# Earlier start of the second feed-forward product's preparation, with activation squares moved to the scalar engine and new issue-order edges

A Trainium2 kernel in Tile, reviewed for correctness before it was run.

## The reference

~~~python
import math
import jax, jax.numpy as jnp
from jax import lax
import numpy as np
D_MODEL = 1024
BATCH = 1
SEQ = 512
DEPTH = 1
ATT_HEADS = 8
ATT_HEAD_DIM = 64
IDX_HEADS = 8
IDX_DIM = 64
TOPK_MAX = 256
Q_BLOCK = 128
ML_HEADS = 4
ML_HEAD_DIM = 128
ML_CHUNK = 64
CONV_WIDTH = 4
D_FF = 4 * D_MODEL
PLE_DIM = 256
ROPE_THETA = 10000.0
LN_EPS = 1e-5
DEEPNORM_ALPHA = (2.0 * DEPTH) ** 0.25
DEEPNORM_BETA = (8.0 * DEPTH) ** -0.25
IDX_W_SCALE = (IDX_HEADS ** -0.5) * (IDX_DIM ** -0.5)
ATT_W = ATT_HEADS * ATT_HEAD_DIM
IDX_QW = IDX_HEADS * IDX_DIM
ML_W = ML_HEADS * ML_HEAD_DIM
SPLIT_SPEC = (
    ('att_q', ATT_W), ('att_k', ATT_HEAD_DIM), ('att_v', ATT_HEAD_DIM),
    ('idx_q', IDX_QW), ('idx_k', IDX_DIM), ('idx_w', IDX_HEADS),
    ('ml_q', ML_W), ('ml_k', ML_W), ('ml_v', ML_W),
    ('ml_i', ML_HEADS), ('ml_f', ML_HEADS), ('ml_o', ML_W),
    ('gate_a', D_MODEL), ('gate_b', D_MODEL),
)
SPLIT_NAMES = tuple(n for n, _ in SPLIT_SPEC)
SPLIT_OFFSETS = tuple(int(o) for o in np.cumsum([w for _, w in SPLIT_SPEC])[:-1])
W_IN_COLS = sum(w for _, w in SPLIT_SPEC)
kernel_name = 'hybrid_dsa_mlstm_block'
def layer_norm(x, g, b):
    xf = x.astype(jnp.float32)
    mu = jnp.mean(xf, axis=-1, keepdims=True)
    var = jnp.mean(jnp.square(xf - mu), axis=-1, keepdims=True)
    y = (xf - mu) * lax.rsqrt(var + LN_EPS) * g.astype(jnp.float32) + b.astype(jnp.float32)
    return y.astype(x.dtype)
def rope_tables(positions, dim):
    inv_freq = 1.0 / (ROPE_THETA ** (jnp.arange(0, dim, 2, dtype=jnp.float32) / dim))
    ang = positions.astype(jnp.float32)[..., None] * inv_freq
    return jnp.cos(ang), jnp.sin(ang)
def apply_rope(x, cos, sin):
    xf = x.astype(jnp.float32)
    x1, x2 = jnp.split(xf, 2, axis=-1)
    c = cos[:, :, None, :]
    s = sin[:, :, None, :]
    return jnp.concatenate([x1 * c - x2 * s, x2 * c + x1 * s], axis=-1).astype(x.dtype)
def dsa_attention(q, k, v, qi, ki, wi):
    B, S = q.shape[0], q.shape[1]
    k_sel = min(TOPK_MAX, S // 4)
    nb = S // Q_BLOCK
    kv = jnp.concatenate([k, v], axis=-1)
    ki32 = ki.astype(jnp.float32)
    key_pos = jnp.arange(S)
    def to_blocks(a):
        return jnp.moveaxis(a.reshape((B, nb, Q_BLOCK) + a.shape[2:]), 1, 0)
    def block(args):
        qb, qib, wb, t0 = args
        tq = t0 + jnp.arange(Q_BLOCK)
        causal = key_pos[None, :] <= tq[:, None]
        logits = jnp.einsum('bthd,bsd->bths', qib.astype(jnp.float32), ki32)
        score = jnp.einsum('bths,bth->bts', jax.nn.relu(logits), wb.astype(jnp.float32) * IDX_W_SCALE)
        score = jnp.where(causal[None], score, -jnp.inf)
        _, idx = lax.top_k(score, k_sel)
        kvg = jax.vmap(lambda a, i: a[i])(kv, idx)
        kg, vg = jnp.split(kvg, 2, axis=-1)
        valid = idx <= tq[None, :, None]
        s = jnp.einsum('bthd,btkd->bthk', qb, kg).astype(jnp.float32) * (ATT_HEAD_DIM ** -0.5)
        s = jnp.where(valid[:, :, None, :], s, -jnp.inf)
        pr = jax.nn.softmax(s, axis=-1)
        return jnp.einsum('bthk,btkd->bthd', pr.astype(vg.dtype), vg)
    out = lax.map(block, (to_blocks(q), to_blocks(qi), to_blocks(wi), jnp.arange(nb) * Q_BLOCK))
    return jnp.moveaxis(out, 0, 1).reshape(B, S, ATT_W)
def causal_dwconv(x, w, b):
    C = x.shape[-1]
    y = lax.conv_general_dilated(x, w[:, None, :], window_strides=(1,), padding=[(CONV_WIDTH - 1, 0)],
                                 dimension_numbers=('NWC', 'WIO', 'NWC'), feature_group_count=C)
    return y + b
def mlstm(q, k, v, i_pre, f_pre):
    B, S, H, d = q.shape
    L = ML_CHUNK
    nc = S // L
    def chunks4(a):
        return a.astype(jnp.float32).reshape(B, nc, L, H, d).transpose(1, 0, 3, 2, 4)
    def chunks3(a):
        return a.astype(jnp.float32).reshape(B, nc, L, H).transpose(1, 0, 3, 2)
    log_f = jax.nn.log_sigmoid(f_pre.astype(jnp.float32))
    tril = jnp.tril(jnp.ones((L, L), dtype=bool))
    def step(carry, xs):
        C, n, m = carry
        qc, kc, vc, ic, lfc = xs
        b = jnp.cumsum(lfc, axis=-1)
        dmat = b[..., :, None] - b[..., None, :] + ic[..., None, :]
        dmat = jnp.where(tril, dmat, -jnp.inf)
        inter = b + m[..., None]
        m_row = jnp.maximum(jnp.max(dmat, axis=-1), inter)
        w_intra = jnp.exp(dmat - m_row[..., None])
        w_inter = jnp.exp(inter - m_row)
        s = jnp.einsum('bhld,bhsd->bhls', qc, kc) * w_intra
        num = w_inter[..., None] * jnp.einsum('bhld,bhde->bhle', qc, C) + jnp.einsum('bhls,bhse->bhle', s, vc)
        den = w_inter * jnp.einsum('bhld,bhd->bhl', qc, n) + jnp.sum(s, axis=-1)
        h = num / jnp.maximum(jnp.abs(den), jnp.exp(-m_row))[..., None]
        b_last = b[..., -1]
        g = b_last[..., None] - b + ic
        m_new = jnp.maximum(b_last + m, jnp.max(g, axis=-1))
        w_k = jnp.exp(g - m_new[..., None])
        decay = jnp.exp(b_last + m - m_new)
        C = decay[..., None, None] * C + jnp.einsum('bhs,bhsd,bhse->bhde', w_k, kc, vc)
        n = decay[..., None] * n + jnp.einsum('bhs,bhsd->bhd', w_k, kc)
        return (C, n, m_new), h
    init = (jnp.zeros((B, H, d, d), jnp.float32), jnp.zeros((B, H, d), jnp.float32), jnp.zeros((B, H), jnp.float32))
    _, hs = lax.scan(step, init, (chunks4(q), chunks4(k), chunks4(v), chunks3(i_pre), chunks3(log_f)))
    return hs.transpose(1, 0, 3, 2, 4).reshape(B, S, H, d)
def head_norm(h, g):
    mu = jnp.mean(h, axis=-1, keepdims=True)
    var = jnp.mean(jnp.square(h - mu), axis=-1, keepdims=True)
    return (h - mu) * lax.rsqrt(var + LN_EPS) * g.astype(jnp.float32).reshape(ML_HEADS, ML_HEAD_DIM)
def setup_inputs(seed: int = 0) -> dict:
    key = jax.random.key(seed)
    ks = jax.random.split(key, 24)
    f32 = jnp.float32
    nrm = lambda k, shape, scale: jax.random.normal(k, shape, f32) * scale
    offsets = jax.random.randint(ks[2], (BATCH,), 0, 4096, dtype=jnp.int32)
    positions = offsets[:, None] + jnp.arange(SEQ, dtype=jnp.int32)[None, :]
    b_f = jnp.broadcast_to(jnp.linspace(3.0, 6.0, ML_HEADS, dtype=f32), (DEPTH, ML_HEADS))
    return {
        'x': nrm(ks[0], (BATCH, SEQ, D_MODEL), 1.0),
        'p': nrm(ks[1], (DEPTH, BATCH, SEQ, PLE_DIM), 1.0),
        'positions': positions,
        'w_in': nrm(ks[3], (DEPTH, D_MODEL, W_IN_COLS), D_MODEL ** -0.5),
        'conv_w': nrm(ks[4], (DEPTH, CONV_WIDTH, 2 * ML_W), CONV_WIDTH ** -0.5),
        'conv_b': nrm(ks[5], (DEPTH, 2 * ML_W), 0.01),
        'b_igate': nrm(ks[6], (DEPTH, ML_HEADS), 0.1),
        'b_fgate': b_f + nrm(ks[7], (DEPTH, ML_HEADS), 0.1),
        'ml_norm_g': 1.0 + nrm(ks[8], (DEPTH, ML_W), 0.02),
        'w_up_a': nrm(ks[9], (DEPTH, ATT_W, D_MODEL), ATT_W ** -0.5),
        'w_up_b': nrm(ks[10], (DEPTH, ML_W, D_MODEL), ML_W ** -0.5),
        'w_out': nrm(ks[11], (DEPTH, D_MODEL, D_MODEL), D_MODEL ** -0.5 * DEEPNORM_BETA),
        'ln1_g': 1.0 + nrm(ks[12], (DEPTH, D_MODEL), 0.02),
        'ln1_b': nrm(ks[13], (DEPTH, D_MODEL), 0.02),
        'w_ff1': nrm(ks[14], (DEPTH, D_MODEL, D_FF), D_MODEL ** -0.5),
        'w_ff2': nrm(ks[15], (DEPTH, D_FF, D_MODEL), D_FF ** -0.5 * DEEPNORM_BETA),
        'w_ple_gate': nrm(ks[16], (DEPTH, D_MODEL, D_MODEL), D_MODEL ** -0.5),
        'w_ple_proj': nrm(ks[17], (DEPTH, PLE_DIM, D_MODEL), PLE_DIM ** -0.5 * DEEPNORM_BETA),
        'ln2_g': 1.0 + nrm(ks[18], (DEPTH, D_MODEL), 0.02),
        'ln2_b': nrm(ks[19], (DEPTH, D_MODEL), 0.02),
    }
def reference(x, p, positions, w_in, conv_w, conv_b, b_igate, b_fgate, ml_norm_g, w_up_a, w_up_b, w_out,
              ln1_g, ln1_b, w_ff1, w_ff2, w_ple_gate, w_ple_proj, ln2_g, ln2_b):
    B, S, _ = x.shape
    cos_a, sin_a = rope_tables(positions, ATT_HEAD_DIM)
    cos_i, sin_i = rope_tables(positions, IDX_DIM)
    h = x
    for l in range(DEPTH):
        parts = dict(zip(SPLIT_NAMES, jnp.split(h @ w_in[l], SPLIT_OFFSETS, axis=-1)))
        q_a = apply_rope(parts['att_q'].reshape(B, S, ATT_HEADS, ATT_HEAD_DIM), cos_a, sin_a)
        k_a = apply_rope(parts['att_k'][:, :, None, :], cos_a, sin_a)[:, :, 0]
        q_i = apply_rope(parts['idx_q'].reshape(B, S, IDX_HEADS, IDX_DIM), cos_i, sin_i)
        k_i = apply_rope(parts['idx_k'][:, :, None, :], cos_i, sin_i)[:, :, 0]
        y_a = dsa_attention(q_a, k_a, parts['att_v'], q_i, k_i, parts['idx_w'])
        qk = jax.nn.silu(causal_dwconv(jnp.concatenate([parts['ml_q'], parts['ml_k']], axis=-1), conv_w[l], conv_b[l]))
        mq, mk = jnp.split(qk, 2, axis=-1)
        mq = mq.reshape(B, S, ML_HEADS, ML_HEAD_DIM)
        mk = mk.reshape(B, S, ML_HEADS, ML_HEAD_DIM) * (ML_HEAD_DIM ** -0.5)
        mv = parts['ml_v'].reshape(B, S, ML_HEADS, ML_HEAD_DIM)
        hm = mlstm(mq, mk, mv, parts['ml_i'] + b_igate[l], parts['ml_f'] + b_fgate[l])
        hm = head_norm(hm, ml_norm_g[l]).reshape(B, S, ML_W).astype(x.dtype)
        y_b = jax.nn.sigmoid(parts['ml_o']) * hm
        merged = jax.nn.sigmoid(parts['gate_a']) * (y_a @ w_up_a[l]) + jax.nn.sigmoid(parts['gate_b']) * (y_b @ w_up_b[l])
        h = layer_norm(DEEPNORM_ALPHA * h + merged @ w_out[l], ln1_g[l], ln1_b[l])
        ff = jnp.square(jax.nn.relu(h @ w_ff1[l])) @ w_ff2[l]
        r = DEEPNORM_ALPHA * h + ff
        r = r + jax.nn.sigmoid(r @ w_ple_gate[l]) * (p[l] @ w_ple_proj[l])
        h = layer_norm(r, ln2_g[l], ln2_b[l])
    return h
_drawn_inputs = setup_inputs
def setup_inputs(seed=0):
    import zlib
    import numpy as np
    out = dict(_drawn_inputs(seed))
    spreads = {}
    factors = {'conv_b': 8.0,
     'b_igate': 64.0,
     'ml_norm_g': 74.622,
     'ln1_g': 2.835,
     'ln2_g': 24.499,
     'ln2_b': 24.0,
     'ln1_b': 6.823,
     'w_up_a': 3.895}
    for name, (base, spread) in spreads.items():
        noise = np.random.default_rng([zlib.crc32(name.encode()), seed]).standard_normal(out[name].shape)
        drawn = base * np.exp(spread * noise) if base else spread * noise
        out[name] = __import__('jax').numpy.asarray(drawn.astype(out[name].dtype))
    for name, factor in factors.items():
        out[name] = (out[name] * factor).astype(out[name].dtype)
    return out
~~~

## The kernel before

This version passed the check below.

Parts that the change does not touch are left out, as marked.

~~~python
from contextlib import ExitStack
import concourse.bass as bass
import concourse.tile as tile
from concourse import mybir
from concourse._compat import with_exitstack
F32 = mybir.dt.float32
F32R = mybir.dt.float32r
I32 = mybir.dt.int32
AF = mybir.ActivationFunctionType
OP = mybir.AluOpType
PSUM = bass.MemoryType.PSUM
P = 128
S = 512
D = 1024
NT = S // P
KD = D // P
HEADS = 8
HD = 64
ML_H = 4
ML_D = 128
DFF = 4096
PLE = 256
TOPK = 128
ALPHA = 2.0 ** 0.25
EPS = 1e-5
IDX_W = (8 ** -0.5) * (64 ** -0.5)
NEG_CAUSAL = -3.0e38
NEG_TAKEN = -3.3e38
MASKED = -1.0e30
C_AQ, C_AK, C_AV, C_IQ, C_IK, C_IW = 0, 512, 576, 640, 1152, 1216
C_MQ, C_MK, C_MV, C_MI, C_MF, C_MO, C_GA, C_GB = 1224, 1736, 2248, 2760, 2764, 2768, 3280, 4304
PI_LO = 3.1415925
TWO_PI = 6.283185307179586
# ... lines 34 to 36 left out
MAGIC = 12582912.0
INV_FREQ = (
# ... lines 39 to 42 left out
def f(ap):
    return ap.bitcast(F32)
@with_exitstack
def block_kernel(ctx: ExitStack, tc: tile.TileContext, t, out):
    nc = tc.nc
    te, ve, se, ge, sy = nc.tensor, nc.vector, nc.scalar, nc.gpsimd, nc.sync
    x_d = t["x"][0]
    p_d = t["p"][0, 0]
    w_in = t["w_in"][0]
    out_d = out[0]
    def pool(name, bufs=1, **kw):
        return tc.alloc_tile_pool(name=name, bufs=bufs, **kw)
    def open_pool(name, side=None, space=None, reuse="tile"):
        kw = {}
        if side:
            kw["side"] = side
        if space:
            kw["space"] = space
        cm = tc.tile_pool(name=name, bufs=1, reuse_waits=reuse, **kw)
        p = cm.__enter__()
        return p, (lambda: cm.__exit__(None, None, None))
    ps_pool, close_ps = open_pool("ps", space=PSUM)
    def acc(name):
        return ps_pool.tile([P, 512], F32, tag="acc", bufs=3, name=name)
    def aux(name):
        return ps_pool.tile([P, 512], F32, tag="aux", bufs=1, name=name)
    def misc(name):
        return ps_pool.tile([P, 512], F32, tag="misc", bufs=4, name=name)
# ... lines 71 to 78 left out
    def gtile(name, dtype=F32R):
        return gpool.tile([P, 4, S], dtype, tag="g", bufs=4, name=name)
# ... lines 81 to 83 left out
    def raw_tile(shape, name):
        return rawpool.tile(shape, F32, tag="wr", bufs=3, name=name)
    def load_w(src, a, b, name, lo_eng=None, pl=None, bufs=3):
        pl = pl or wpool
        raw = raw_tile([P, a, b], name + "r")
        if isinstance(src, list):
            c = 0
            for s_ in src:
                sy.dma_start(raw[:, :, c:c + s_.shape[-1]], s_)
                c += s_.shape[-1]
        else:
            sy.dma_start(raw, src)
        hi = pl.tile([P, a, b], F32R, tag="wh", bufs=bufs, name=name + "h")
        lo = pl.tile([P, a, b], F32R, tag="wl", bufs=bufs, name=name + "l")
        se.copy(hi, raw)
        (lo_eng or ge).tensor_sub(lo, raw, f(hi))
        return hi, lo
    def chunked(src):
        return src.rearrange("(k p) c -> p k c", p=P)
    def mm3(ps, sh, sl, mh, ml, first, last, **kw):
        te.matmul(ps, sh, mh, start=first, stop=False, **kw)
        te.matmul(ps, sh, ml, start=False, stop=False, **kw)
        te.matmul(ps, sl, mh, start=False, stop=last, **kw)
    def transpose4(dst, src, k0):
        for k in range(4):
            te.transpose(dst[:, k * P:(k + 1) * P], src[:, (k0 + k) * P:(k0 + k + 1) * P], ident)
    ident = const.tile([P, P], F32, name="ident")
    ge.memset(ident, 1.0)
    ge.affine_select(out=ident, in_=ident, compare_op=OP.is_equal, fill=0.0, base=0,
                     pattern=[[-1, P]], channel_multiplier=1)
    bias0 = const.tile([P, P], F32, name="bias0")
    ge.memset(bias0, 0.0)
    ge.affine_select(out=bias0, in_=bias0, compare_op=OP.is_ge, fill=MASKED, base=0,
                     pattern=[[-1, P]], channel_multiplier=1)
    idle = aux("idle")
    for _ in range(14):
        te.transpose(idle[:, 0:P], ident, ident)
    mhalf = const.tile([P, 8], F32, name="mhalf")
    ve.memset(mhalf, -0.5)
    yaHL = ypool.tile([P, 8, S], F32R, tag="y", name="yaHL")
    yaH, yaL = yaHL[:, 0:4], yaHL[:, 4:8]
    xH = xpool.tile([P, KD, S], F32R, name="xH")
    xL = xpool.tile([P, KD, S], F32R, name="xL")
    xrs = big.tile([P, NT, D], F32, tag="big", bufs=1, name="xrs")
    def columns(kk, cols, name, lo_eng=None):
        rows = w_in[kk * 256:(kk + 1) * 256]
        return load_w([chunked(rows[:, c0:c0 + n]) for c0, n in cols], 2, sum(c[1] for c in cols), name + "w", lo_eng)
    def form_a(cols, name, lo_eng=None, first=0, bank=acc, early=()):
        width = sum(c[1] for c in cols)
        banks = {i: (aux if i == 0 else bank)(name + str(i)) for i in range(first, NT)}
        for kk in range(4):
            wh, wl = early[kk] if kk < len(early) else columns(kk, cols, name, lo_eng)
            for i in banks:
                for k in range(2):
                    kg = kk * 2 + k
                    mm3(banks[i][:, :width], xH[:, kg, i * P:(i + 1) * P], xL[:, kg, i * P:(i + 1) * P],
                        wh[:, k, :], wl[:, k, :], kg == 0, kg == KD - 1)
        return banks
    def take(i):
        xr = xrs[:, i]
# ... lines 144 to 151 left out
    take(0)
    early.append(columns(0, kv, "kv", None))
    take(1)
    take(2)
    take(3)
    def swapped(ap, n):
        a = ap.ap
        return bass.AP(tensor=ap.tensor, offset=ap.offset + 32, ap=[list(a[0]), [64, n], [-32, 2], [1, 32]])
    def rope(ps, i, n, dst, eng):
        t1 = att.tile([P, n, 2, 32], F32, tag="t1", bufs=1, name="t1")
        t2 = att.tile([P, n, 2, 32], F32, tag="t2", bufs=2, name="t2")
# ... lines 163 to 169 left out
    def stacks(src, n, name, tag, bufs):
        st = att.tile([P, n, P], F32R, tag=tag, bufs=bufs, name=name)
        for g in range(n // 4):
# ... lines 173 to 177 left out
            ve.tensor_sub(o[64:128], v[64:128], f(o[64:128]))
        return st
    kiH = att.tile([P, S], F32R, name="kiH")
    kiL = att.tile([P, S], F32R, name="kiL")
    kaH = att.tile([P, S], F32R, name="kaH")
    kaL = att.tile([P, S], F32R, name="kaL")
    vHL = att.tile([P, NT, P], F32R, name="vHL")
    vH0 = att.tile([P, NT, P], F32R, name="vH0")
    ge.memset(f(vH0), 0.0)
    wi = const.tile([P, NT, HEADS], F32, name="wi")
    b1 = form_a(kv, "kv", bank=misc, early=early)
    ifp = xpool.tile([P, NT, P], F32, tag="grow", name="ifp")
# ... lines 190 to 193 left out
    pos_i = const.tile([P, NT], I32, name="pos_i")
    sy.dma_start(pos_i, t["positions"][0].rearrange("(i p) -> p i", p=P))
    invf = const.tile([P, 32], F32, name="invf")
    sy.dma_start(invf, bass.AP(tensor=t["inv_freq"].tensor, offset=t["inv_freq"].offset, ap=[[0, P], [1, 32]]))
    cosd = const.tile([P, NT, 2, 32], F32, name="cosd")
    sind = const.tile([P, NT, 2, 32], F32, name="sind")
    pos_f = const.tile([P, NT], F32, name="pos_f")
    ve.tensor_copy(pos_f, pos_i)
    ang = att.tile([P, NT, 32], F32, tag="t1", bufs=1, name="ang")
    ve.tensor_mul(ang, pos_f[:, :, None].to_broadcast([P, NT, 32]), invf[:, None, :].to_broadcast([P, NT, 32]))
    for which in range(2):
        kq = att.tile([P, NT, 32], F32, tag="t2", bufs=2, name="kq")
        rr = att.tile([P, NT, 32], F32, tag="rl", bufs=2, name="rr")
        if which:
            ve.tensor_scalar(kq, ang, 1.0 / TWO_PI, 0.25, op0=OP.mult, op1=OP.add)
            ve.tensor_scalar(kq, kq, MAGIC, MAGIC, op0=OP.add, op1=OP.subtract)
        else:
            ve.tensor_scalar(kq, ang, 1.0 / TWO_PI, MAGIC, op0=OP.mult, op1=OP.add)
            ve.tensor_scalar(kq, kq, MAGIC, None, op0=OP.subtract)
# ... lines 213 to 222 left out
        if which:
            se.activation(cosd[:, :, 0, :], rr, AF.Sin)
            ve.tensor_copy(cosd[:, :, 1, :], cosd[:, :, 0, :])
        else:
            se.activation(sind[:, :, 1, :], rr, AF.Sin)
            ve.tensor_scalar(sind[:, :, 0, :], sind[:, :, 1, :], -1.0, None, op0=OP.mult)
    cw = const.tile([P, 4, 8], F32, name="cw")
    cb = const.tile([P, 8], F32, name="cb")
    cwr = att.tile([5, 1024], F32, tag="pr", bufs=3, name="cwr")
# ... lines 232 to 234 left out
    for c in range(8):
        te.transpose(pcw[:, c * 8:c * 8 + 5], cwr[:, c * P:(c + 1) * P], ident[:5, :5])
    pv = pcw[:, :64].rearrange("p (c j) -> p j c", j=8)
    ve.tensor_copy(cw, pv[:, 0:4, :])
    ve.tensor_copy(cb, pv[:, 4, :])
    for i in range(NT):
        ve.tensor_scalar(wi[:, i, :], b1[i][:, 192:200], IDX_W, None, op0=OP.mult)
        ps = misc("kp")
        for n, o in enumerate((128, 0)):
            k2 = att.tile([P, 1, 2, 64], F32, tag="k2", bufs=2, name="k2")
            rope(b1[i][:, o:o + 64], i, 1, k2, ve)
            te.transpose(ps[:, n * P:(n + 1) * P], k2.rearrange("p n a b -> p (n a b)"), ident)
        split(ps[:, 0:P], kiH[:, i * P:(i + 1) * P], kiL[:, i * P:(i + 1) * P])
        split(ps[:, P:2 * P], kaH[:, i * P:(i + 1) * P], kaL[:, i * P:(i + 1) * P])
        split(b1[i][:, 64:128], vHL[:, i, 0:64], vHL[:, i, 64:128])
        se.copy(vH0[:, i, 0:64], b1[i][:, 64:128])
    aqq = big.tile([P, 2, NT, S], F32, tag="big", bufs=1, name="aqq")
# ... lines 252 to 256 left out
    for i in range(1, NT):
# ... lines 258 to 261 left out
        sc = att.tile([P, n], F32, name=f"sc{i}")
        for h in range(HEADS):
            ps = misc("lg")
            te.matmul(ps[:, :n], st[:, h, :], kiH[:, :n], start=True, stop=False)
            te.matmul(ps[:, :n], st[:, h, :], kiL[:, :n], start=False, stop=True)
            rl = att.tile([P, S], F32, tag="rl", bufs=2, name="rl")[:, :n]
            se.activation(rl, ps[:, :n], AF.Relu)
            if h == 0:
                ve.tensor_scalar(sc, rl, wi[:, i, h:h + 1], None, op0=OP.mult)
            else:
                ve.scalar_tensor_tensor(sc, rl, wi[:, i, h:h + 1], sc, op0=OP.mult, op1=OP.add)
        ge.affine_select(out=sc[:, i * P:], in_=sc[:, i * P:], compare_op=OP.is_ge, fill=NEG_CAUSAL, base=0,
                         pattern=[[-1, P]], channel_multiplier=1)
        scores[i] = sc
    def choose(i):
        sc = scores[i]
        for r in range(TOPK // 8):
            m8 = att.tile([P, 8], F32, tag="m8", bufs=4, name="m8")
# ... lines 280 to 283 left out
    bi = const.tile([ML_H, 1], F32, name="bi")
    bf = const.tile([ML_H, 1], F32, name="bf")
    am = xpool.tile([ML_H, S], F32, name="am")
    amHL = xpool.tile([36, S], F32R, name="amHL")
    cols = xpool.tile([P, NT, 8], F32, name="cols")
    sel = xpool.tile([36, ML_H, P], F32R, name="sel")
    def row_gates():
        pif = acc("pif")
        for i in range(NT):
            te.transpose(pif[:, i * P:(i + 1) * P], ifp[:, i, :], ident)
        se.dma_start(bi, t["b_igate"][0][:, None])
        se.dma_start(bf, t["b_fgate"][0][:, None])
        zf = att.tile([ML_H, S], F32, tag="rl", bufs=2, name="zf")
        l1 = att.tile([ML_H, S], F32, tag="rl", bufs=2, name="l1")
        bb = att.tile([ML_H, S], F32, tag="t1", bufs=1, name="bb")
# ... lines 299 to 314 left out
        for i in range(NT):
            te.transpose(pc[:, i * 8:i * 8 + 4], zf[:, i * P:(i + 1) * P], ident[:ML_H, :ML_H])
            te.transpose(pc[:, i * 8 + 4:i * 8 + 8], bb[:, i * P:(i + 1) * P], ident[:ML_H, :ML_H])
        ve.tensor_copy(cols, pc[:, :32].rearrange("p (i c) -> p i c", c=8))
        ge.memset(f(sel), 0.0)
# ... lines 320 to 323 left out
    def gate(d, which):
        c0 = (C_GA, C_GB)[which] + d * P
        wh, wl = load_w(chunked(w_in[:, c0:c0 + P]), KD, P, "wg")
        pg = acc("pg")
        for k in range(KD):
            mm3(pg, wh[:, k, :], wl[:, k, :], xH[:, k, :], xL[:, k, :], k == 0, k == KD - 1)
        if d % 2 == 0 and which == 0:
            pairs[d // 2] = gtile("th", F32)
        th = pairs[d // 2][:, d % 2 * 2 + which]
# ... lines 333 to 335 left out
    def scores_of(i, g):
        n = (i + 1) * P
        prs = []
        st8 = att.tile([P, 3, 4], F32, tag="st8", bufs=3, name="st8")
        for par in range(2):
            pr = att.tile([P, 2, S], F32, tag="pr", bufs=3, name="pr")
            for hh in range(2):
                h = g * 4 + hh * 2 + par
                c = par * 2 + hh
                ps = misc("sp")
                te.matmul(ps[:, :n], qs[i][:, h, :], kaH[:, :n], start=True, stop=False)
                te.matmul(ps[:, :n], qs[i][:, h, :], kaL[:, :n], start=False, stop=True)
                sm = att.tile([P, S], F32, tag="sm", bufs=2, name="sm")[:, :n]
                ve.tensor_tensor_reduce(out=sm, in0=ps[:, :n], in1=biases[i], op0=OP.add, op1=OP.min,
# ... lines 350 to 358 left out
    def values_of(i, g, prs):
        yps = aux("yps")
        for j in range(i + 1):
# ... lines 362 to 364 left out
            pH = att.tile([P, 4 * P], F32R, tag="ptH", bufs=2, name="ptH")
            pL = att.tile([P, 4 * P], F32R, tag="ptL", bufs=2, name="ptL")
# ... lines 367 to 369 left out
        up_ = att.tile([64, 4 * P], F32, tag="sm", bufs=2, name="yup")
        ys = att.tile([P, 2, P], F32, tag="ysum", bufs=1, name="ysum")
# ... lines 372 to 390 left out
    def cell_inputs(half):
        if half == 0:
            va = big.tile([P, NT, ML_H, 2, 130], F32R, tag="big", bufs=1, name="va")
# ... lines 394 to 423 left out
    for n, (i, g) in enumerate(units):
        if g == 0 and i + 2 < NT:
            choose(i + 2)
        if g == 0 and i + 1 < NT:
            queries(i + 1)
        if n == 4:
# ... lines 430 to 439 left out
    og = ml.tile([P, NT, 512], F32, name="og")
    grow = xpool.tile([P, 512], F32, tag="grow", name="grow")
# ... lines 442 to 449 left out
    def conv_silu(c, name):
        wh, wl = load_w(chunked(w_in[:, C_MQ + c * P:C_MQ + (c + 1) * P]), KD, P, name)
        ps = acc(name + "c")
        for k in range(KD):
            mm3(ps, wh[:, k, :], wl[:, k, :], xH[:, k, :], xL[:, k, :], k == 0, k == KD - 1)
        a = ml.tile([P, S], F32, tag="cva", bufs=2, name="cva")
        se.activation(a, ps, AF.Identity, bias=cb[:, c:c + 1], scale=cw[:, 3, c:c + 1])
# ... lines 457 to 459 left out
        th = ml.tile([P, S], F32, tag="cvt", bufs=2, name="cvt")
        se.activation(th, a, AF.Tanh, scale=0.5)
        ve.scalar_tensor_tensor(a, th, 1.0, a, op0=OP.add, op1=OP.mult)
        hi = ml.tile([P, S], F32R, tag=name + "h", bufs=2, name=name + "h")
        lo = ml.tile([P, S], F32R, tag=name + "l", bufs=2, name=name + "l")
        split(a, hi, lo)
        return hi, lo
    def cell_weights(h, qk):
        (qh, ql), (kh, kl) = qk
        nab = aux("nab")
        te.matmul(nab, sel[:, h, :], amHL, start=True, stop=True)
        ws = []
        for j in range(NT):
            n = S - j * P
            ps = misc("st")
            mm3(ps[:, :n], kh[:, j * P:(j + 1) * P], kl[:, j * P:(j + 1) * P], qh[:, j * P:], ql[:, j * P:], True, True)
            e = ml.tile([P, S], F32, tag="e", bufs=4, name="e")[:, :n]
            se.activation(e, nab[:, j * P:], AF.Exp, bias=cols[:, j, h:h + 1])
# ... lines 478 to 480 left out
            wh = ml.tile([P, n], F32R, tag=f"wH{j}", bufs=1, name="wH")
            wl = ml.tile([P, n], F32R, tag=f"wL{j}", bufs=1, name="wL")
            split(e, wh, wl)
            ws.append((wh, wl))
        return ws
    ybH, ybL = xH[:, 0:4], xL[:, 0:4]
    hns = {}
    def cell_values(h, ws):
        sm = ml.tile([P, NT, 8], F32, tag="smm", bufs=2, name="smm")
        mvv = ml.tile([P, NT, 2], F32, tag="mvv", bufs=2, name="mvv")
        hn = ml.tile([P, NT, 130], F32, tag="hn", bufs=4, name="hn")
        for i in range(NT):
            ps = misc("hp")[:, 0:260]
            for j in range(i + 1):
                o = (i - j) * P
                te.matmul(ps, ws[j][0][:, o:o + P], va[:, j, h], start=j == 0, stop=False)
                te.matmul(ps[:, 0:130], ws[j][1][:, o:o + P], va[:, j, h, 0], start=False, stop=j == i)
            se.copy(hn[:, i, :], ps[:, 130:260])
            ve.tensor_add(hn[:, i, :], ps[:, 0:130], hn[:, i, :])
            st6 = ml.tile([P, 6], F32, tag="st6", bufs=3, name="st6")
# ... lines 501 to 513 left out
    def cell_out(h):
# ... lines 515 to 517 left out
        for i in range(NT):
            te.transpose(ps[:, i * P:(i + 1) * P], hn[:, i, 0:P], ident)
        ys = ml.tile([P, S], F32, tag="cvt", bufs=2, name="ybs")
        se.activation(ys, ps, AF.Copy, scale=0.5)
        split(ys, ybH[:, h], ybL[:, h])
    def up(d, which, yH, yL):
        uh, ul = load_w(chunked(t[("w_up_a", "w_up_b")[which]][0][:, d * P:(d + 1) * P]), 4, P, "wu")
        pu = acc("pu")
        for k in range(4):
            mm3(pu, uh[:, k, :], ul[:, k, :], yH[:, k, :], yL[:, k, :], k == 0, k == 3)
        m = gates[d, which]
        ve.scalar_tensor_tensor(m, m, 1.0, pu, op0=OP.add, op1=OP.mult)
    qk = [(conv_silu(0, "mq"), conv_silu(4, "mk"))]
    for h in range(ML_H):
        ws = cell_weights(h, qk[h])
        if h + 1 < ML_H:
            qk.append((conv_silu(h + 1, "mq"), conv_silu(h + 5, "mk")))
        else:
            output_gate()
        cell_values(h, ws)
# ... lines 538 to 548 left out
    def place(name, shape, dtype, n=None, pl=None):
        if n is None:
            n = len(places) % 4
            places.append(n)
        return (pl or w2).tile(shape, dtype, tag=f"w8{n}", bufs=1, name=name)
    def load_half(src, k, hh, name, lo_eng=None, pl=None):
# ... lines 555 to 557 left out
        split(raw, w[:, 0], w[:, 1], lo_eng)
        return w[:, 0], w[:, 1]
    mpool, close_m = open_pool("m", side="right")
    ms = []
    for d in range(0, KD, 2):
        sums = []
        for e in (d, d + 1):
            up(e, 1, ybH, ybL)
            m = mpool.tile([P, S], F32, tag="m", bufs=4, name="m")
            ve.tensor_add(m, gates[e, 0], gates[e, 1])
            sums.append(m)
        both = gtile("mHL")
        for e, m in enumerate(sums):
            mh, ml_ = both[:, 2 * e], both[:, 2 * e + 1]
            se.activation(mh, m, AF.Copy, scale=0.5)
            ve.scalar_tensor_tensor(ml_, m, 0.5, f(mh), op0=OP.mult, op1=OP.subtract)
            ms.append((mh, ml_))
    close_m()
    close_w()
# ... lines 577 to 579 left out
    r = hpool.tile([P, NT, D], F32, name="r")
    HB11, HB21, HB22, HT1, HT2, HT3, HT4 = range(7)
    hcp, close_hc = open_pool("hc", side="left")
    hcH = hcp.tile([P, 7, 4, 256], F32R, name="hcH")
    hcL = hcp.tile([P, 7, 4, 256], F32R, name="hcL")
# ... lines 585 to 588 left out
    def row(name, pl):
        a = t[name]
        tl = pl.tile([P, D], F32, name=name + "row")
        se.dma_start(tl, bass.AP(tensor=a.tensor, offset=a.offset, ap=[[0, P], [1, D]]))
        return tl
    g1, be1 = row("ln1_g", ln), row("ln1_b", ln)
    def layer_norm(pl, src, dst, g, b, done=None, pieces=2, cut=D):
        st = pl.tile([P, pieces, 6], F32, tag="lst", bufs=2, name="lst")
# ... lines 597 to 599 left out
        ag = pl.tile([P, 6], F32, tag="lag", bufs=2, name="lag")
# ... lines 601 to 616 left out
        if cut < D:
            if done:
                done(slice(cut, D))
    def half_product(ps, sh, sl, ws):
        for k, (wh, wl) in enumerate(ws):
            mm3(ps, sh(k), sl(k), wh, wl, k == 0, k == len(ws) - 1)
    def blocks(ws):
        return [(wh[:, k, :], wl[:, k, :]) for wh, wl in ws for k in range(2)]
    hb = [hbp.tile([P, 4, 256], F32, name=f"hb{kk}") for kk in range(2)]
    def h_factors(i):
# ... lines 627 to 632 left out
        if i < 2:
            for kk in range(2):
                se.copy(hb[kk][:, :, o], ps[kk].rearrange("p (k q) -> p k q", k=4))
                put((HB11, HB21)[kk], ps[kk])
            return
        b12 = ln.tile([P, 512], F32, tag="b12", bufs=1, name="b12")
        se.copy(b12, ps[0])
        put(HB22, ps[1])
        v = [p_.rearrange("p (k q) -> p k q", k=4) for p_ in ps]
        ve.tensor_sub(v[0], v[0], hb[0][:, :, o])
        ve.tensor_sub(ps[1], ps[1], b12)
        p2, p3 = misc("hps2"), misc("hps3")
        v2, v3 = (p_.rearrange("p (k q) -> p k q", k=4) for p_ in (p2, p3))
# ... lines 646 to 651 left out
    pwd = dpool.tile([P, NT, D], F32, name="pwd")
    def ple_inputs():
# ... lines 654 to 656 left out
        pTH, pTL = pT[:, 0], pT[:, 1]
        for c in range(2):
            ps = (aux, acc)[c]("pps")
            for i in range(NT):
                te.transpose(ps[:, i * P:(i + 1) * P], prw[:, i, c * P:(c + 1) * P], ident)
            split(ps, pTH[:, c, :], pTL[:, c, :])
        wp = [load_half(t["w_ple_proj"][0], 0, hh, "wp", (ge, ve)[hh]) for hh in range(2)]
        return pTH, pTL, wp
    w_ff1, w_ff2 = t["w_ff1"][0], t["w_ff2"][0]
    ff1_rows = w_ff1.rearrange("(j h c p) f -> p j h c f", j=2, h=2, c=2, p=P)
    NP = DFF // P // 2
    order = list(range(8, 16)) + list(range(8))
    loads = []
    def left_factors(q, half):
        raw = raw_tile([P, 2, 2, 256], "w1r")
        for j in range(2):
            loads.append(sy.dma_start(raw[:, j], ff1_rows[:, j, half, :, q * 256:(q + 1) * 256]))
        a11, a21, a12, a22 = (raw[:, j, :, i * P:(i + 1) * P] for j in range(2) for i in range(2))
        sums = W1S.tile([P, 4, 2, P], F32, tag="sums", bufs=2, name="sums")
        ge.tensor_add(sums[:, 0], a21, a22)
        ge.tensor_sub(sums[:, 2], a11, a21)
        ge.tensor_sub(sums[:, 1], sums[:, 0], a11)
        ge.tensor_sub(sums[:, 3], a12, sums[:, 1])
        hi = W1S.tile([P, 7, 2, P], F32R, tag="w1h", bufs=2, name="w1h")
        lo = W1S.tile([P, 7, 2, P], F32R, tag="w1l", bufs=2, name="w1l")
        for o, src in ((slice(0, 2), raw[:, :, :, 0:P]), (2, a22), (slice(3, 7), sums)):
            split(src, hi[:, o], lo[:, o], ge if q == order[0] and o != 2 and o.start == 0 else ve)
        return hi, lo
    w_out = t["w_out"][0]
    wo = [[load_half(w_out, k, 0, "wo", (ve, ge)[k % 2]) for k in range(4)]]
    for i in range(NT):
        sy.dma_start(r[:, i, :], x_d[i * P:(i + 1) * P, :])
    wo.append([load_half(w_out, k, 1, "wo", ge, wb) for k in range(4)])
    def out_projection(i, hh):
        c, tok = slice(hh * 512, (hh + 1) * 512), slice(i * P, (i + 1) * P)
        ps = acc("po")
        half_product(ps, lambda d: ms[d][0][:, tok], lambda d: ms[d][1][:, tok], blocks(wo[hh]))
        ve.scalar_tensor_tensor(r[:, i, c], r[:, i, c], ALPHA, ps, op0=OP.mult, op1=OP.add)
    def first_norm(i):
# ... lines 696 to 707 left out
    W1S, close_w1s = open_pool("w1s", side="right")
    factors = [left_factors(order[0], half) for half in range(2)]
    first_norm(NT - 1)
    h_factors(NT - 2)
    pwss = []
    def ple_projection(i, hh):
        ps = acc("ppw")
        tok = slice(i * P, (i + 1) * P)
        half_product(ps, lambda k: pTH[:, k, tok], lambda k: pTL[:, k, tok], blocks(wp[hh:hh + 1]))
        if i == 0:
            pwss.append(gtile("pws", F32))
        pws = pwss[hh][:, i]
        se.copy(pws, ps)
# ... lines 721 to 731 left out
    GROUPS = 4
    spilled = {g: dpool.tile([P, 2, 2, 4, 256], F32, name=f"spill{g}") for g in (2, 3)}
    def ff1(q, acts):
        ws = factors if q == order[0] else [left_factors(q, half) for half in range(2)]
        pairs_ = ((A11, HB11), (S2, HT2), (S3, HT3), (S1, HT1), (A12, HB21), (A22, HT4), (S4, HB22))
        ps = [(misc if n < 4 else acc)("pf")[:, :256] for n in range(7)]
        for half, (wh, wl) in enumerate(ws):
            for n, (a, b) in enumerate(pairs_):
                for c in range(2):
                    k = half * 2 + c
                    mm3(ps[n], wh[:, a, c], wl[:, a, c], hcH[:, b, k], hcL[:, b, k], k == 0, k == 3)
        u = fp.tile([P, 4, 256], F32, tag="u", bufs=2, name="u")
        m1, u2, v2 = (fp.tile([P, 256], F32, tag="u2", bufs=3, name=n) for n in ("m1", "u2", "v2"))
        se.copy(m1, ps[0])
        ve.tensor_add(u2, ps[1], m1)
        ve.tensor_add(u[:, 3], ps[2], u2)
        ve.tensor_add(v2, ps[3], u2)
        ve.tensor_add(u[:, 2], ps[5], u[:, 3])
        ve.tensor_add(u[:, 3], ps[3], u[:, 3])
        ve.tensor_add(u[:, 0], ps[4], m1)
        ve.tensor_add(u[:, 1], ps[6], v2)
        se.activation(u, u, AF.Relu)
        for c in range(2):
            v = u[:, 2 * c:2 * c + 2]
            if q in order[-4:]:
                se.activation(acts[c][:, :, q % 4], v, AF.Square)
            else:
                ge.tensor_mul(acts[c][:, :, q % 4], v, v)
    ff2_rows = w_ff2.rearrange("(q j p) c -> j p q c", j=2, p=P)
    B11, B12, B21, B22 = (0, 0), (0, 1), (1, 0), (1, 1)
    HOMES = [dict(zip((B12, B11, B22, B21), s_)) for s_ in ((0, 1, 2, 3), ("x8", 1, 2, 0), (3, 1, 2, "x8"), (0, 1, 2, 3))]
    def load(g, w):
        if g < GROUPS:
            home = HOMES[g][w]
            shape = [P, 4, 512]
            tl = tail.tile(shape, F32, tag="x8", bufs=1, name="b") if home == "x8" else place("b", shape, F32, home)
            sy.dma_start(tl, ff2_rows[w[0], :, 4 * g:4 * g + 4, w[1] * 512:(w[1] + 1) * 512])
            quarters.setdefault(g, {})[w] = tl
    def factor(pl, src, kind, width, bufs=1, lo_eng=None):
        hi = pl.tile([P, 4, width], F32R, tag=kind + "h", bufs=bufs, name=kind + "h")
        lo = pl.tile([P, 4, width], F32R, tag=kind + "l", bufs=bufs, name=kind + "l")
        split(src, hi, lo, lo_eng)
        return hi, lo
    acts = {}
    def group_acts(g):
        acts[g] = gtile("uL", F32), gtile("uH", F32)
        return [a.rearrange("p (a b) (c q) -> p a (b c) q", a=2, c=2) for a in acts[g]]
    views = {}
    quarters = {}
    B = B11, B12, B21, B22
    for n, q in enumerate(order):
        g = q // 4
        if q % 4 == 0:
            views[g] = group_acts(g)
        ff1(q, views[g])
        if n == 0:
            for a in todo:
                ple_projection(*a)
        if n in (5, 9):
            for c in range(2):
                sy.dma_start(spilled[order[n - 2] // 4][:, c], views[order[n - 2] // 4][c])
        if 7 <= n < 11:
            with tc.issue_after(loads[-1].ins):
                load(0, B[n - 7])
        if n == 12:
            b11, b12, b21, b22 = (quarters[0][w] for w in B)
            f1, close_f1 = open_pool("f1", side="right")
            begun = factor(f1, b11, "w", 512), factor(f1, views[0][0][:, 0], "a", 256)
        if n >= 12:
            p = n - 12
            ge.tensor_sub(b11[:, p], b12[:, p], b11[:, p])
            ge.tensor_sub(b12[:, p], b22[:, p], b12[:, p])
    close_fp()
    close_hc()
    late, close_late = open_pool("late", side="left")
    def load_acts(g):
        if g in spilled:
            views[g] = group_acts(g)
            for c in range(2):
                sy.dma_start(views[g][c], spilled[g][:, c])
    def ff2_steps(g):
        (a11, a21), (a12, a22) = ([v[:, 0], v[:, 1]] for v in views[g])
        b11, b12, b21, b22 = (quarters[g][w] for w in B)
        fac = lambda a, b, eng=None: (factor(late, b, "w", 512, 2, eng), factor(late, a, "a", 256, 2))
        yield begun if g == 0 else fac(a11, b11)
        if g > 0:
            ge.tensor_sub(b11, b12, b11)
        s1 = late.tile([P, 4, 256], F32, tag="s1", bufs=1, name="s1")
        ge.tensor_add(s1, a21, a22)
        load_acts(g + 1)
        yield fac(a12, b21)
        load(g + 1, B12)
        s3, s2 = a21, late.tile([P, 4, 256], F32, tag="s2", bufs=1, name="s2")
        ge.tensor_sub(s2, s1, a11)
        s4 = ge.tensor_sub(a12, a12, s2)
        if g > 0:
            ge.tensor_sub(b12, b22, b12)
        yield fac(s1, b11)
        load(g + 1, B11)
        t2 = late.tile([P, 4, 512], F32, tag="t2", bufs=1, name="t2")
        with tc.issue_after(s4.ins):
            ge.tensor_sub(t2, b22, b11)
        yield fac(a12, b22)
        load(g + 1, B22)
        ge.tensor_sub(s3, a11, s3)
        yield fac(s2, t2)
        ge.tensor_sub(b21, b21, t2)
        yield fac(s3, b12)
        load(g + 1, B21)
        yield fac(a22, b21)
    steps = [(g, n) for g in range(GROUPS) for n in range(7)]
    gens, banks = {}, {}
    for w, maker in ((0, misc), (1, misc), (4, acc)):
        for s in range(2):
            banks[w, s] = maker("pf2")
    for s in range(2):
        banks[2, s] = banks[3, s] = banks[5, s] = banks[6, s] = (acc, aux)[s]("pf2")
    def operands(g, n):
        if g not in gens:
            gens[g] = ff2_steps(g)
        return next(gens[g])
    def ff2(g, n, ops, s):
        (wh, wl), (ah, al) = ops
        ps = banks[n, s]
        tok = slice(s * P, (s + 1) * P)
        one = n in (0, 1, 4)
        for q in range(4):
            start = q == 0 and (g == 0 if one else n in (2, 5))
            mm3(ps, ah[:, q, tok], al[:, q, tok], wh[:, q], wl[:, q], start, q == 3, skip_group_check=True)
        if one:
            if g == GROUPS - 1:
                if n == 0:
                    se.copy(e16[:, s], ps)
                if n == 4:
                    ve.tensor_add(e16[:, s], e16[:, s], ps)
                    for i, c in ((s, 1), (2 + s, 0), (2 + s, 1)):
                        rs = r[:, i, c * 512:(c + 1) * 512]
                        ge.tensor_add(rs, rs, e16[:, s])
                else:
                    rs = r[:, s, 0:512]
                    ve.scalar_tensor_tensor(rs, rs, ALPHA if n == 0 else 1.0, ps, op0=OP.mult, op1=OP.add)
            return
        i, c = {2: (2 + s, 1), 3: (s, 1), 5: (2 + s, 1), 6: (2 + s, 0)}[n]
        rs = r[:, i, c * 512:(c + 1) * 512]
        if g == 0 and n != 5:
            ve.scalar_tensor_tensor(rs, rs, ALPHA, ps, op0=OP.mult, op1=OP.add)
        else:
            ve.tensor_add(rs, rs, ps)
    w_pg = t["w_ple_gate"][0]
    wg = [[], []]
    def load_gate(hh, k):
        n = hh * 4 + k
        raw = raw_tile([P, 2, 512], "wpgr")
        with tc.issue_after(begin_gate.ins):
            sy.dma_start(raw, chunked(w_pg[k * 256:(k + 1) * 256, hh * 512:(hh + 1) * 512]))
        shape = [P, 2, 2, 512]
        if n < 2:
            w = tail.tile(shape, F32R, name=f"wpg{k}")
        elif n == 2:
            w = tail.tile(shape, F32R, tag="x8", bufs=1, name="wpgx")
        elif n < 7:
            w = place("wpg", shape, F32R, (1, 2, 0, 3)[n - 3])
        else:
            w = gtile("wpg").rearrange("p (a b) c -> p a b c", a=2)
        split(raw, w[:, 0], w[:, 1], ge if hh == 0 or k % 2 else ve)
        wg[hh] += blocks([(w[:, 0], w[:, 1])])
    def gate_inputs(i):
        tok = slice(i * P, (i + 1) * P)
        for kk in range(2):
            ps = misc("rps")
            transpose4(ps, r[:, i, :], kk * 4)
            v = ps.rearrange("p (k q) -> p k q", k=4)
            split(v, rH[:, kk * 4:kk * 4 + 4, tok], rL[:, kk * 4:kk * 4 + 4, tok])
    ops = operands(*steps[0])
    for k, (g, n) in enumerate(steps):
        last = g == GROUPS - 1
        if k == 1:
            close_f1()
            close_w1s()
            tail, close_tail = open_pool("tail", side="right")
            rH = tail.tile([P, KD, S], F32R, name="rH")
            rL = tail.tile([P, KD, S], F32R, name="rL")
            e16 = tail.tile([P, 2, 512], F32, name="e16")
        nxt = operands(*steps[k + 1]) if k + 1 < len(steps) else None
        if last and n == 0:
            pws = [gtile("pw", F32).rearrange("p (a b) c -> p a (b c)", a=2) for _ in range(2)]
            for j in range(2):
                begin_gate = sy.dma_start(pws[j], pwd[:, 2 * j:2 * j + 2])
            pw = [pws[i // 2][:, i % 2] for i in range(NT)]
        if last and 2 <= n <= 5:
            load_gate(0, n - 2)
        for s in range(2):
            ff2(g, n, ops, s)
            if last and n == 6:
                gate_inputs(s)
        ops = nxt
# ... lines 928 to 930 left out
    def gated(i, c, ps):
        th = end.tile([P, S], F32, tag="th", bufs=2, name="th2")[:, :c.stop - c.start]
# ... lines 933 to 935 left out
    def gate_product(i, hh, parts=1):
        tok, n = slice(i * P, (i + 1) * P), 512 // parts
        for q in range(parts):
            c = slice(q * n, (q + 1) * n)
            ps = acc("pg2")[:, :n]
            half_product(ps, lambda k: rH[:, k, tok], lambda k: rL[:, k, tok], [(wh[:, c], wl[:, c]) for wh, wl in wg[hh]])
            gated(i, slice(hh * 512 + q * n, hh * 512 + (q + 1) * n), ps)
    def second_norm(i, **kw):
        tok = slice(i * P, (i + 1) * P)
        layer_norm(end, r[:, i, :], pw[i], g2, be2, lambda c: sy.dma_start(out_d[tok, c], pw[i][:, c]), **kw)
    gate_product(0, 0)
    for k in range(4):
# ... lines 948 to 967 left out
_INS = ["x", "p", "positions", "w_in", "conv_w", "conv_b", "b_igate", "b_fgate", "ml_norm_g", "w_up_a", "w_up_b",
        "w_out", "ln1_g", "ln1_b", "w_ff1", "w_ff2", "w_ple_gate", "w_ple_proj", "ln2_g", "ln2_b"]
def kernel(**inputs):
    import numpy as np
    import concourse.bacc as bacc
    from concourse.bass_utils import run_bass_kernel_spmd as run
    nc = bacc.Bacc("TRN2", target_bir_lowering=False, num_devices=1, dynamic_dma_scratch_size=1024)
    arrays, t = {}, {}
    for name in _INS:
        arrays[f"in_{name}"] = np.ascontiguousarray(inputs[name])
    arrays["in_inv_freq"] = np.array(INV_FREQ, dtype=np.uint32).view(np.float32)
    for name in _INS + ["inv_freq"]:
        a = arrays[f"in_{name}"]
        t[name] = nc.dram_tensor(f"in_{name}", a.shape, mybir.dt.from_np(a.dtype), kind="ExternalInput").ap()
    out = nc.dram_tensor("out", (1, S, D), F32, kind="ExternalOutput").ap()
    with tile.TileContext(nc, schedule_with_timeline_sim=True) as tc:
        block_kernel(tc, t, out)
    r = run(nc, [arrays], core_ids=[0])
    return r.results[0]["out"]
~~~

## The change

The change takes work off GpSimd in the first feed-forward phase by squaring every activation on ScalarE. It moves the first group's w_ff2 loads, its first hi/lo factors and the Strassen-style `b11` weight differences to earlier trips, so that the second product can start without a wait. The GpSimd differences are queued behind each trip's left-factor sums. The two halves of products 2 and 5 are issued in order on TensorE.

~~~diff
--- before.py
+++ after.py
@@ -102,9 +102,9 @@
         return src.rearrange("(k p) c -> p k c", p=P)
     def mm3(ps, sh, sl, mh, ml, first, last, **kw):
         te.matmul(ps, sh, mh, start=first, stop=False, **kw)
         te.matmul(ps, sh, ml, start=False, stop=False, **kw)
-        te.matmul(ps, sl, mh, start=False, stop=last, **kw)
+        return te.matmul(ps, sl, mh, start=False, stop=last, **kw)
     def transpose4(dst, src, k0):
         for k in range(4):
             te.transpose(dst[:, k * P:(k + 1) * P], src[:, (k0 + k) * P:(k0 + k + 1) * P], ident)
     ident = const.tile([P, P], F32, name="ident")
@@ -665,9 +665,9 @@
     w_ff1, w_ff2 = t["w_ff1"][0], t["w_ff2"][0]
     ff1_rows = w_ff1.rearrange("(j h c p) f -> p j h c f", j=2, h=2, c=2, p=P)
     NP = DFF // P // 2
     order = list(range(8, 16)) + list(range(8))
-    loads = []
+    loads, sums_done = [], []
     def left_factors(q, half):
         raw = raw_tile([P, 2, 2, 256], "w1r")
         for j in range(2):
             loads.append(sy.dma_start(raw[:, j], ff1_rows[:, j, half, :, q * 256:(q + 1) * 256]))
@@ -675,9 +675,9 @@
         sums = W1S.tile([P, 4, 2, P], F32, tag="sums", bufs=2, name="sums")
         ge.tensor_add(sums[:, 0], a21, a22)
         ge.tensor_sub(sums[:, 2], a11, a21)
         ge.tensor_sub(sums[:, 1], sums[:, 0], a11)
-        ge.tensor_sub(sums[:, 3], a12, sums[:, 1])
+        sums_done.append(ge.tensor_sub(sums[:, 3], a12, sums[:, 1]))
         hi = W1S.tile([P, 7, 2, P], F32R, tag="w1h", bufs=2, name="w1h")
         lo = W1S.tile([P, 7, 2, P], F32R, tag="w1l", bufs=2, name="w1l")
         for o, src in ((slice(0, 2), raw[:, :, :, 0:P]), (2, a22), (slice(3, 7), sums)):
             split(src, hi[:, o], lo[:, o], ge if q == order[0] and o != 2 and o.start == 0 else ve)
@@ -752,12 +752,9 @@
         ve.tensor_add(u[:, 1], ps[6], v2)
         se.activation(u, u, AF.Relu)
         for c in range(2):
             v = u[:, 2 * c:2 * c + 2]
-            if q in order[-4:]:
-                se.activation(acts[c][:, :, q % 4], v, AF.Square)
-            else:
-                ge.tensor_mul(acts[c][:, :, q % 4], v, v)
+            se.activation(acts[c][:, :, q % 4], v, AF.Square)
     ff2_rows = w_ff2.rearrange("(q j p) c -> j p q c", j=2, p=P)
     B11, B12, B21, B22 = (0, 0), (0, 1), (1, 0), (1, 1)
     HOMES = [dict(zip((B12, B11, B22, B21), s_)) for s_ in ((0, 1, 2, 3), ("x8", 1, 2, 0), (3, 1, 2, "x8"), (0, 1, 2, 3))]
     def load(g, w):
@@ -789,19 +786,20 @@
                 ple_projection(*a)
         if n in (5, 9):
             for c in range(2):
                 sy.dma_start(spilled[order[n - 2] // 4][:, c], views[order[n - 2] // 4][c])
-        if 7 <= n < 11:
+        if 5 <= n < 9:
             with tc.issue_after(loads[-1].ins):
-                load(0, B[n - 7])
-        if n == 12:
+                load(0, B[n - 5])
+        if n == 9:
             b11, b12, b21, b22 = (quarters[0][w] for w in B)
             f1, close_f1 = open_pool("f1", side="right")
             begun = factor(f1, b11, "w", 512), factor(f1, views[0][0][:, 0], "a", 256)
-        if n >= 12:
-            p = n - 12
-            ge.tensor_sub(b11[:, p], b12[:, p], b11[:, p])
-            ge.tensor_sub(b12[:, p], b22[:, p], b12[:, p])
+        with tc.issue_after(sums_done[-1].ins):
+            if 9 <= n <= 12:
+                ge.tensor_sub(b11[:, n - 9], b12[:, n - 9], b11[:, n - 9])
+            if n >= 12:
+                ge.tensor_sub(b12[:, n - 12], b22[:, n - 12], b12[:, n - 12])
     close_fp()
     close_hc()
     late, close_late = open_pool("late", side="left")
     def load_acts(g):
@@ -839,9 +837,9 @@
         yield fac(s3, b12)
         load(g + 1, B21)
         yield fac(a22, b21)
     steps = [(g, n) for g in range(GROUPS) for n in range(7)]
-    gens, banks = {}, {}
+    gens, banks, before = {}, {}, []
     for w, maker in ((0, misc), (1, misc), (4, acc)):
         for s in range(2):
             banks[w, s] = maker("pf2")
     for s in range(2):
@@ -854,11 +852,18 @@
         (wh, wl), (ah, al) = ops
         ps = banks[n, s]
         tok = slice(s * P, (s + 1) * P)
         one = n in (0, 1, 4)
-        for q in range(4):
-            start = q == 0 and (g == 0 if one else n in (2, 5))
-            mm3(ps, ah[:, q, tok], al[:, q, tok], wh[:, q], wl[:, q], start, q == 3, skip_group_check=True)
+        def product():
+            for q in range(4):
+                start = q == 0 and (g == 0 if one else n in (2, 5))
+                mm = mm3(ps, ah[:, q, tok], al[:, q, tok], wh[:, q], wl[:, q], start, q == 3, skip_group_check=True)
+            before.append(mm)
+        if s == 1 and n in (2, 5):
+            with tc.issue_after(before[-1].ins):
+                product()
+        else:
+            product()
         if one:
             if g == GROUPS - 1:
                 if n == 0:
                     se.copy(e16[:, s], ps)
~~~

## The check

The check is the build for the chip, then a run in the instruction-level simulator with its race detector on. The run must end, and the outputs must be finite and agree with the reference within bounds. The ways it can end:

A. it passes
B. a data race: two accesses to the same memory (SBUF, PSUM or DRAM) that nothing orders, a PSUM bank conflict among them
C. a semaphore race: a wait that different increments can meet, or an increment or clear that is not ordered with a wait and can change what the wait sees
D. deadlock or hang: instructions wait on each other for ever, whether the build finds the cycle, the simulator stops, or the run times out
E. NaN or inf turns up in an output or on the way
F. wrong values: finite, but they differ from the reference by more than the check allows
G. a read of memory that was never written or still holds another tile's data, or an access out of bounds
H. the build refuses the kernel: no space, an operand or instruction that the hardware rules do not allow, or a check of the builder such as low-precision accumulation
I. the chip stops the program with an error

## The review, before the run

**1. The moved `begun` block (highest risk).**
- `order = list(range(8, 16)) + list(range(8))`, so trips n = 0..3 fill group 2, 4..7 group 3, 8..11 group 0 and 12..15 group 1.
- `views[0]` is created at n = 8, when q = 0.
- Each trip writes one quarter: `se.activation(acts[c][:, :, q % 4], v, AF.Square)`.
- The view comes from `"p (a b) (c q) -> p a (b c) q"` on a [P, 4, 512] tile. It is [P, 2, 4, 256], with the third axis indexed by q % 4.

The old code ran `factor(f1, views[0][0][:, 0], "a", 256)` at n = 12, after q = 0, 1, 2 and 3 had all been written. The new code runs it at n = 9, just after `ff1(order[9] = 1)`. By then only indices 0 and 1 exist.

The operand `[:, 0]` is [P, 4, 256] and covers all four indices, so 512 of 1024 columns per partition have no writer in this tile. The squares for q = 2 and 3 come later in the code. Tile therefore orders them after this read as a write-after-read, and no dependency can supply the data.

What those bytes hold: `gtile` has tag "g" and `bufs=4`. By n = 8 the slots have been used by `th`, `mHL`, `pws` and groups 2 and 3. Group 0 reuses a slot, most likely one that group 2 left after its spill at n = 5. The unwritten half still belongs to that earlier tile, so the simulator should refuse the read in `split`. Without that check, `ff2(0, 0)` would use `ah[:, q, tok]` for q = 2, 3 with foreign activations and give wrong values.

**2. Weight half of the same block.** `load(0, B[n - 5])` brings B11, B12, B21 and B22 at n = 5..8, so all four are in `quarters[0]` by n = 9. The homes w80..w83 were last held by `pT`, the two `w_ple_proj` halves and a `w_out` half. The visible last use is `ple_projection` at n = 0, so the slot waits can be met. Safe.

**3. Split difference loop.** `b11[:, n - 9]` runs at n = 9..12 and `b12[:, n - 12]` at n = 12..15, four slices each. Slice p of b11 reads b12[p] three trips before b12[p] is overwritten. The b11 factor precedes the first b11 overwrite in the code. Safe.

**4. Issue edges on GpSimd.** `sums_done[-1]` at trip n was appended by that trip's `left_factors`, or before the loop for n = 0. It always precedes the block in code order and sits on the same engine, so there is no cycle. For n < 9 the block is empty.

**5. Issue edges on TensorE.** For s = 1 and n in (2, 5), `before[-1]` is the last matmul of the s = 0 half of the same step. `mm3` now returns it. The edge points backwards in code order, so there is no cycle. The accumulation start flags are unchanged: `n in (2, 5)` with q = 0. Bank assignments are unchanged too.

**6. Pool order.** `f1` opens on the right above `w1s`. `fp` and `hc` stay open from n = 9 to n = 15, so its space is the same as at n = 12. The later closes are in the same order.

**7. Squares on ScalarE.** The last four trips already did this with the same shapes, [P, 2, 256]. The values and fp32 dtype are unchanged. Safe.

**8. Spills.** At n = 5 and n = 9 the DMAs read groups 2 and 3, each complete by then (n = 3 and n = 7). Safe.

**Least trusted place:** the activation operand of `begun` at `if n == 9`. The weight side is ready there; the activation side is half written.

A 2%, B 2%, C 0%, D 3%, E 3%, F 6%, G 82%, H 2%, I 0%.

Forecast: G.

## The result

The version read memory that it had not written, or went out of bounds.

~~~text
RuntimeError: Attempt to read data for sbuf tensor uL_5467 (id: 731) accessed memory that's potentially conflicting with
  - uL_4365 (line 80, id: 636)
~~~

## The repair

A later version passed the same check. Against the failing version:

~~~diff
--- before.py
+++ after.py
@@ -787,19 +787,21 @@
         if n in (5, 9):
             for c in range(2):
                 sy.dma_start(spilled[order[n - 2] // 4][:, c], views[order[n - 2] // 4][c])
         if 5 <= n < 9:
             with tc.issue_after(loads[-1].ins):
                 load(0, B[n - 5])
         if n == 9:
             b11, b12, b21, b22 = (quarters[0][w] for w in B)
             f1, close_f1 = open_pool("f1", side="right")
-            begun = factor(f1, b11, "w", 512), factor(f1, views[0][0][:, 0], "a", 256)
+            begun = [factor(f1, b11, "w", 512)]
+        if n == 12:
+            begun.append(factor(f1, views[0][0][:, 0], "a", 256))
         with tc.issue_after(sums_done[-1].ins):
             if 9 <= n <= 12:
                 ge.tensor_sub(b11[:, n - 9], b12[:, n - 9], b11[:, n - 9])
             if n >= 12:
                 ge.tensor_sub(b12[:, n - 12], b22[:, n - 12], b12[:, n - 12])
     close_fp()
     close_hc()
     late, close_late = open_pool("late", side="left")
     def load_acts(g):
~~~

## Why

The fault is a half-written operand, and one line of the change causes it. Under `if n == 9:` the code runs `begun = factor(f1, b11, "w", 512), factor(f1, views[0][0][:, 0], "a", 256)`. The weight operand is ready there, but the activation operand is not.

`order = list(range(8, 16)) + list(range(8))` puts group 0 at trips n = 8..11, as q = 0..3. `views[0]` is made at n = 8. Each trip writes one quarter of each tile through `acts[c][:, :, q % 4]`. Because `ff1(q, views[g])` stands before the `if n == 9` block, exactly quarters 0 and 1 have writers when that block is traced.

The operand `views[0][0][:, 0]` is [P, 4, 256], which is all four quarters. Quarters 2 and 3 are 512 fp32 columns, or 2 KiB per partition, with no earlier writer in this tile. Their squares come later in the code, at n = 10 and 11. Tile can only order them behind the read, so no dependency can bring the data in time.

The tile comes from `gpool.tile([P, 4, S], dtype, tag="g", bufs=4, name=name)`. Its slot was used before, so the unwritten bytes still belong to the previous holder. That matches the message: a read of `uL_5467` conflicts with `uL_4365`, an earlier tile of the same name. In the code shown, only `group_acts` names tiles `uL`, and groups 2 and 3 are the two made before group 0.

The repair splits the pair. `begun = [factor(f1, b11, "w", 512)]` stays at n = 9, and `begun.append(factor(f1, views[0][0][:, 0], "a", 256))` moves to n = 12. By then q = 0..3 have all been squared, so every byte read has a writer earlier in the code and Tile orders the read after it. This is a cure, not a silenced check.

The weight factor cannot move to n = 12 with it, because `ge.tensor_sub(b11[:, n - 9], b12[:, n - 9], b11[:, n - 9])` starts overwriting `b11` at n = 9. `begun` becomes a list, and `(wh, wl), (ah, al) = ops` unpacks it as before.

The rest of the change stays in the version that passed and has no part in the fault. That covers the squares on ScalarE, the value returned by `mm3`, the `issue_after` edges on GpSimd and TensorE, the loads moved to `5 <= n < 9`, and the two difference ranges.

The message does not say outright which group `uL_4365` belonged to. Group 2 is the likelier, since its spill at n = 5 comes before group 0's first write, while group 3's spill comes at n = 9. The ids point the same way if they number SBUF tiles in the order the code makes them: the shown code makes 95 from group 2's `uL` to group 0's, which is 731 - 636, and 53 from group 3's. The message also does not name the instruction that read. That it is in `factor` follows from the code and from the repair.

## On a chip

Yes, by the code: with no check the two unwritten quarters would hold an earlier tile's data, `ah` and `al` would carry it into the first product of group 0 for q = 2 and 3, and that product is added into `r`. The outputs would be wrong with no error. This rests on the code alone and was not run.

## The review in hindsight

The review was right, in the letter and in the place. The deciding step was to lay `order` out trip by trip and compare it with the moved read: "By then only indices 0 and 1 exist." It then used the rearranged shape to show that `[:, 0]` spans all four indices. It also saw that the later squares become write-after-read, which separates this from a data race.

It named the likely previous holder as a group 2 tile. The message agrees that the holder was an earlier `uL` tile and does not name the group, though its ids fit group 2. No step in the review needed for the forecast turned out wrong.

## What to carry to other kernels

When a block is moved to an earlier loop trip, check each of its operands separately: list which trips write each slice and compare that with the whole extent the block reads. A tile filled one slice per trip is ready as a whole only after the last of those trips, and automatic ordering puts later-traced writes behind the read, not before it. If one operand is ready early and another is not, split the block, and keep the early part ahead of any in-place overwrite of its source.
